# A change to a kernel

A Trainium2 kernel in raw Bass. Each change is traced through the code before it is run; then its result is given, and at the end why.

## The inputs

From the reference program:

~~~python
D_MODEL = 1024
BATCH = 1
SEQ = 512
DEPTH = 1
DEC_BATCH = 8
DEC_SEQ = 4
PAST_LEN = 256
PAGE_SIZE = 128
N_HEADS = 8
HEAD_DIM = 64
D_ATTN = N_HEADS * HEAD_DIM
D_RNN = 512
N_RG_BLOCKS = 8
RG_BLOCK = D_RNN // N_RG_BLOCKS
CONV_W = 4
RG_C = 8.0
MOBA_BLOCK = 256
MOBA_TOP_K = 3
NUM_BUCKETS = 32
MAX_DISTANCE = 128
D_FF = -(-8 * D_MODEL // (3 * 256)) * 256
D_IN = 3 * D_ATTN + 2 * D_RNN + 2 * D_MODEL
Q_CHUNK = 64
RMS_EPS = 1e-6
NEG_INF = -1e30
kernel_name = "hybrid_moba_rglru_decode_step"
_drawn_inputs = setup_inputs
def setup_inputs(seed: int = 0) -> dict:
    key = jax.random.key(seed)
    ks = jax.random.split(key, 32)
    nrm = lambda k, shape, s: jax.random.normal(k, shape, jnp.float32) * s
    n_pages = PAST_LEN // PAGE_SIZE
    used = DEC_BATCH * n_pages
    n_phys = used + max(1, used // 4)
    page_table = jax.random.permutation(ks[4], n_phys)[:used].reshape(DEC_BATCH, n_pages).astype(jnp.int32)
    a0 = jax.random.uniform(ks[17], (DEPTH, D_RNN), jnp.float32, 0.9, 0.999)
    s = a0 ** (1.0 / RG_C)
    rg_lambda = jnp.log(s) - jnp.log1p(-s)
    return {
        "x_prompt": nrm(ks[0], (BATCH, SEQ, D_MODEL), 1.0),
        "x_sample": nrm(ks[1], (DEC_BATCH, DEC_SEQ, D_MODEL), 1.0),
        "cache_k": nrm(ks[2], (DEPTH, n_phys, PAGE_SIZE, N_HEADS, HEAD_DIM), 1.0),
        "cache_v": nrm(ks[3], (DEPTH, n_phys, PAGE_SIZE, N_HEADS, HEAD_DIM), 1.0),
        "page_table": page_table,
        "state_conv": nrm(ks[5], (DEPTH, DEC_BATCH, CONV_W - 1, D_RNN), 1.0),
        "state_h": nrm(ks[6], (DEPTH, DEC_BATCH, D_RNN), 0.5),
        "norm_mix_pre": 1.0 + nrm(ks[7], (DEPTH, D_MODEL), 0.01),
        "norm_mix_post": 1.0 + nrm(ks[8], (DEPTH, D_MODEL), 0.01),
        "w_in": nrm(ks[9], (DEPTH, D_MODEL, D_IN), D_MODEL ** -0.5),
        "rel_bias": nrm(ks[10], (NUM_BUCKETS, N_HEADS), 0.5),
        "conv_w": nrm(ks[11], (DEPTH, CONV_W, D_RNN), 0.5),
        "conv_b": nrm(ks[12], (DEPTH, D_RNN), 0.01),
        "rg_w_r": nrm(ks[13], (DEPTH, N_RG_BLOCKS, RG_BLOCK, RG_BLOCK), RG_BLOCK ** -0.5),
        "rg_b_r": nrm(ks[14], (DEPTH, D_RNN), 0.01),
        "rg_w_i": nrm(ks[15], (DEPTH, N_RG_BLOCKS, RG_BLOCK, RG_BLOCK), RG_BLOCK ** -0.5),
        "rg_b_i": nrm(ks[16], (DEPTH, D_RNN), 0.01),
        "rg_lambda": rg_lambda,
        "w_proj_attn": nrm(ks[18], (DEPTH, D_ATTN, D_MODEL), D_ATTN ** -0.5),
        "w_proj_rnn": nrm(ks[19], (DEPTH, D_RNN, D_MODEL), D_RNN ** -0.5),
        "w_out": nrm(ks[20], (DEPTH, D_MODEL, D_MODEL), D_MODEL ** -0.5),
        "norm_ffn_pre": 1.0 + nrm(ks[21], (DEPTH, D_MODEL), 0.01),
        "norm_ffn_post": 1.0 + nrm(ks[22], (DEPTH, D_MODEL), 0.01),
        "w_gate_up": nrm(ks[23], (DEPTH, D_MODEL, 2 * D_FF), D_MODEL ** -0.5),
        "w_down": nrm(ks[24], (DEPTH, D_FF, D_MODEL), D_FF ** -0.5),
    }
def setup_inputs(seed=0):
    import zlib
    import numpy as np
    out = dict(_drawn_inputs(seed))
    spreads = {}
    factors = {'norm_mix_pre': 4.652,
     'norm_mix_post': 34.615,
     'rg_b_r': 43.017,
     'rg_b_i': 28.473,
     'norm_ffn_pre': 34.159,
     'norm_ffn_post': 61.061,
     'conv_b': 4.633}
    for name, (base, spread) in spreads.items():
        noise = np.random.default_rng([zlib.crc32(name.encode()), seed]).standard_normal(out[name].shape)
        drawn = base * np.exp(spread * noise) if base else spread * noise
        out[name] = __import__('jax').numpy.asarray(drawn.astype(out[name].dtype))
    for name, factor in factors.items():
        out[name] = (out[name] * factor).astype(out[name].dtype)
    return out
~~~

## The kernel

This version passes the check below. Parts that the changes do not touch are left out, as marked.

~~~python
import math
from contextlib import ExitStack
import numpy as np
import concourse.bass as bass
from concourse import mybir
F32 = mybir.dt.float32
F32R = mybir.dt.float32r
I32 = mybir.dt.int32
ALU = mybir.AluOpType
ACT = mybir.ActivationFunctionType
AP = bass.AP
P = 128
D = 1024
KD = D // P
SEQ = 512
DEC_B, DEC_T = 8, 4
TS = DEC_B * DEC_T
T = SEQ + TS
HT = T // 2
HEADS, DH = 8, 64
DA = HEADS * DH
PAIRS = DA // P
DR = 512
RGB = 64
CW = 4
# ... lines 26 to 30 left out
TT = SEQ // P
NB, MAXD = 32, 128
# ... lines 33 to 37 left out
RELW = 640
# ... lines 39 to 41 left out
Q_ORDER = (3, 2, 1, 0)
PT_W = 3 * (TT - 1) + TT
PT_USES = ((3, 0), (3, 1), (2, 0), (2, 1), (1, 2), (0, 2))
# ... lines 45 to 64 left out
DOWN_K = [8, 8, KF - 16]
SERIES = 9
# ... lines 67 to 77 left out
def program(nc, x_prompt, x_sample, cache_k, cache_v, page_table, state_conv, state_h,
# ... lines 79 to 84 left out
    dist_bias = nc.dram_tensor("dist_bias", (HEADS, RELW), F32, kind="Internal").ap()
# ... lines 86 to 100 left out
    xin_hi = put("xin_hi", [P, KD, T], F32R)
    xin_lo = put("xin_lo", [P, KD, T], F32R)
    ident = put("ident", [P, P])
    ones = put("ones", [P, P])
    prm = put("prm", [P, 56])
# ... lines 106 to 133 left out
    stT = put("stT", [P, PAIRS, 32])
    stcol = put("stcol", [P, PAIRS, 36])
    prm_it = put("prm_it", [P, 8])
    bd = put("bd", [P, 2, P])
    xp = put("xp", [P, SEQ + CW - 1])
    xps = put("xps", [P, DEC_B, DEC_T + CW - 1])
# ... lines 140 to 158 left out
    rel33 = put("rel33", [NB + 1, HEADS], where=w)
    bktab = put("bktab", [NB + 1, RELW], where=w)
    drow = put("drow", [HEADS, RELW], where=w)
    pages = put("pages", [1, DEC_B * NPG], I32, where=w)
    sp = [put(f"sp{i}", [P, 4], where=w) for i in range(6)]
# ... lines 164 to 263 left out
    with ExitStack() as ctx:
        def sem(name):
            return ctx.enter_context(nc.semaphore(name))
        ps = ctx.enter_context(nc.psum_tensor("ps", [P, 8, 512], F32))
# ... lines 268 to 276 left out
        rel_in = sem("rel_in")
# ... lines 278 to 280 left out
        dist_out = sem("dist_out")
        consts = sem("consts")
# ... lines 283 to 289 left out
        xt_lo = sem("xt_lo")
        small_T = sem("small_T")
        small_c = sem("small_c")
        sp_act = sem("sp_act")
        sp_dve = sem("sp_dve")
# ... lines 295 to 298 left out
        kv_out = sem("kv_out")
        it_ready = sem("it_ready")
        q_spread = sem("q_spread")
# ... lines 302 to 307 left out
        tp_free = sem("tp_free")
        mi_ready = sem("mi_ready")
        mi_free = sem("mi_free")
# ... lines 311 to 314 left out
        o_free = sem("o_free")
# ... lines 316 to 322 left out
        rg_done = sem("rg_done")
        st_saved = sem("st_saved")
# ... lines 325 to 327 left out
        mix_free = sem("mix_free")
# ... lines 329 to 435 left out
        def tile_of(buf, k, k0=0):
            flat = buf[:, :, :].rearrange("p k t -> p (k t)")
            return halves(flat[:, bass.ds(k * T + k0 * T, T)])
        SP_ABS = 3
# ... lines 440 to 442 left out
        def _(sp_):
            e = sp_
            wi = w_in[0].rearrange("(kt p) n -> p kt n", p=P)
# ... lines 446 to 450 left out
            def load(i, s, src, k=KD):
                e.wait_ge(lo_done, i + 1)
                for k0, k1 in ((0, 4), (4, k)):
                    e.dma_start(w_raw[s][:, k0:k1, :], src[:, k0:k1, :]).then_inc(w_in_slot[s], 16)
# ... lines 455 to 459 left out
            for i in range(2):
                load(i, i, wi[:, :, 512 * i:512 * i + P])
            e.wait_ge(page_in, 16)
            page = [e.value_load(pages[0:1, j:j + 1], min_val=0, max_val=n_phys - 1)
                    for j in range(DEC_B * NPG)]
            def load_pages(cache, dst, done, it, part):
                for j in range(8 * part, 8 * part + 8):
                    src = cache[0].rearrange("n t h d -> n t (h d)")[bass.ds(page[j], 1), :, bass.ds(it * P, P)]
# ... lines 468 to 480 stand in the diff
                        e.wait_ge(dist_out, 16)
                        e.dma_start(biasT[:, :, :], src).then_inc(bias_in, 16)
                        e.wait_ge(mi_free, it * 9 + 1)
                        for g, wrg in enumerate((rg_w_r, rg_w_i)):
                            for blk in range(2):
                                rows = slice(RGB * blk, RGB * blk + RGB)
                                e.dma_start(bd[rows, g, rows],
                                            wrg[0][bass.ds(it * 2 + blk, 1)].rearrange("o c d -> c (o d)")
                                            ).then_inc(bd_in, 16)
                    if j in (2, 3) and first:
# ... lines 491 to 494 left out
                e.wait_ge(mi_free, it * 9 + 4)
                for g, (op, os) in enumerate(((new_k_prompt, new_k_sample), (new_v_prompt, new_v_sample))):
                    dst = op[0, 0].rearrange("(tt p) h d -> p tt (h d)", p=P)[:, :, bass.ds(it * P, P)]
                    e.dma_start(dst, tok[:, g, 0:TT, :]).then_inc(kv_out, 16)
                    dst = os[0].rearrange("b t h d -> (b t) (h d)")[:, bass.ds(it * P, P)]
                    e.dma_start(dst, tok[0:TS, g, TT, :]).then_inc(kv_out, 16)
                if not last:
# ... lines 502 to 507 stand in the diff
            with e.Fori(1, PAIRS - 1) as it:
                iteration(it)
            iteration(PAIRS - 1, last=True)
            with e.Fori(0, GT_TAIL // 2) as n:
                for s in range(2):
                    load(n * 2 + (C_TAIL + s), s, wi[:, :, bass.ds(n * (2 * P) + 2560 + (PAIRS * GT_IT + s) * P, P)])
# ... lines 514 to 517 left out
            for i in range(KD):
                e.wait_ge(lo_done, C_MIX + i + 1)
                for k0, wp in ((0, wpa), (PAIRS, wpr)):
                    e.dma_start(w_raw[i % 2][:, k0:k0 + PAIRS, :], wp[:, :, i * P:i * P + P]).then_inc(w_in_slot[i % 2], 16)
# ... lines 522 to 553 left out
            def load_gu(col, s):
                g = wgu[:, :, bass.ds(col, P)]
                for k0 in (0, KQ):
                    e.dma_start(g_raw[s][:, k0:k0 + KQ, :], g[:, k0:k0 + KQ, :]).then_inc(g_raw_in[s], 16)
                e.dma_start(e_raw[s][:, 0:KQ, :], wgu[:, 0:KQ, bass.ds(col + DFF, P)]).then_inc(u1_in[s], 16)
            def load_u2(col, s):
                e.dma_start(u2_raw[s][:, :, :], wgu[:, KQ:KD, bass.ds(col + DFF, P)]).then_inc(u2_in[s], 16)
# ... lines 561 to 566 left out
            def load_down(m, c, s):
                k0 = sum(DOWN_K[:c])
# ... lines 569 to 590 left out
            e.wait_ge(kv_out, 64 * (PAIRS + 1))
# ... lines 592 to 594 left out
        def _(e):
            e.memset(ident[:, :], 0.0).then_inc(consts, 1)
            e.wait_ge(consts, 1)
            e.affine_select(out=ident[:, :], in_=ident[:, :], compare_op=ALU.not_equal, fill=1.0,
                            base=0, pattern=[[-1, P]], channel_multiplier=1).then_inc(consts, 1)
# ... lines 600 to 604 left out
            e.memset(rep8[:, :], 0.0).then_inc(consts, 1)
            e.wait_ge(consts, 3)
            rep = rep8[:, :].rearrange("p (b k) -> p b k", k=8)
            e.affine_select(out=rep, in_=rep, compare_op=ALU.not_equal, fill=1.0,
                            base=0, pattern=[[0, P // 8], [-1, 8]], channel_multiplier=1).then_inc(consts, 1)
            e.memset(mask_s[:, :], 0.0).then_inc(consts, 1)
            e.wait_ge(consts, 5)
            own = mask_s[:, PAST:KS].rearrange("p (j g t) -> p j g t", j=NJ, g=NG)
            e.affine_select(out=own, in_=own, compare_op=ALU.is_ge, fill=NEG,
                            base=0, pattern=[[-8, NJ], [-GR, NG], [0, DEC_T]], channel_multiplier=1).then_inc(consts, 1)
            e.wait_ge(consts, 6)
            e.affine_select(out=own, in_=own, compare_op=ALU.is_ge, fill=NEG,
                            base=7, pattern=[[8, NJ], [GR, NG], [0, DEC_T]], channel_multiplier=-1).then_inc(consts, 1)
            e.memset(q_bd[:, :, :], 0.0).then_inc(consts, 1)
            e.memset(q_all[:, :, :], 0.0).then_inc(consts, 1)
            e.memset(bd[:, :, :], 0.0).then_inc(consts, 1)
            e.memset(xp[:, 0:CW - 1], 0.0).then_inc(consts, 1)
            e.memset(xc[:, :], 0.0).then_inc(consts, 1)
            e.wait_ge(dist_out, 16)
            for h in range(2):
                rows = slice(4 * h, 4 * h + 4)
                e.dma_start(bias8_rev[rows, :, DEC_T:DEC_T + PAST], AP(dist_bias.tensor, h * RELW + 128, [[1, 4], [2 * RELW, PAIRS], [1, PAST]])
                            ).then_inc(bias8_in, 16)
                e.dma_start(bias8_rev[rows, :, 0:DEC_T],
                            AP(dist_bias.tensor, h * RELW + 124, [[1, 4], [2 * RELW, PAIRS], [1, DEC_T]])).then_inc(bias8_in, 16)
            e.wait_ge(bias8_in, 64)
            e.tensor_copy(bias8[0:8, :, 0:PAST], bias8_rev[0:8, :, DEC_T:DEC_T + PAST][:, :, ::-1]).then_inc(consts, 1)
            for b in range(DEC_B):
# ... lines 633 to 649 stand in the diff
                        src = bt(qT[rows, SEQ:T])[:, NG * j:NG * j + NG, :]
                        cols = slice(8 * j + 4 * h, 8 * j + 4 * h + DEC_T)
# ... lines 652 to 661 stand in the diff
                e.wait_ge(tile_free[0], it * 4 + 4)
                e.tensor_tensor(gp[:, :], gb[:, :], gb[:, :], ALU.mult).then_inc(gelu_step, 1)
                count = e.to_reg(it * 3 + 1)
                e.wait_ge(consts, 12)
                e.wait_ge(gelu_step, count)
                e.tensor_scalar(gp[:, :], gp[:, :], GELU_C2, GELU_C1, ALU.mult, ALU.add).then_inc(gelu_step, 1)
                e.wait_ge(gelu_step, it * 3 + 2)
                e.tensor_tensor(gp[:, :], gp[:, :], gb[:, :], ALU.mult).then_inc(gelu_step, 1)
                count = e.to_reg(it * 12 + 9)
                e.wait_ge(small_c, 6)
                e.wait_ge(rg_step, count)
                e.tensor_copy(stcol[:, bass.ds(it, 1), 27:28], sq[:, SEQ - 1:SEQ])
                e.tensor_copy(stcol[:, bass.ds(it, 1), 28:36],
                              sq[:, SEQ:EXT].rearrange("p (b k) -> p b k", b=DEC_B)[:, :, DEC_T]
                              ).then_inc(st_saved, 1)
            e.wait_ge(rg_done, PAIRS + 1)
# ... lines 678 to 710 left out
        def _(e):
            def steps(s, bank, xh, xl, ks, first, last, ready=None, base=1, hs=(0, 1), w=None):
                wh, wl = w or (w_hi[s], w_lo[s])
                for kw, kx in ks:
                    if ready is not None:
                        e.wait_ge(ready, kx + base)
                    for wt, xt in ((wh, xh), (wh, xl), (wl, xh)):
                        for h in hs:
                            mm = e.matmul(ps[:, bank + h, 0:HT], wt[:, kw, :], xt[:, kx, h * HT:h * HT + HT],
                                          start=first and wt is wh and xt is xh,
                                          stop=last and (kw, kx) == ks[-1] and wt is wl)
                    first = False
                return mm
            def split_ready(i):
                e.wait_ge(lo_done, i + 3)
            e.wait_ge(consts, 2)
            def x_T(tt):
                e.wait_ge(xs_done, tt + 1)
                rows = P if tt < TT else TS
                for hf in range(2 if tt < TT else 1):
                    f = 2 * tt + hf
                    if f >= 4:
                        e.wait_ge(xt_lo, f - 3)
                    kts = range(4 * hf, 4 * hf + 4) if tt < TT else range(KD)
                    for n, kt in enumerate(kts):
# ... lines 736 to 761 stand in the diff
                def mi_wait(use):
                    e.wait_ge(mi_free, it * 9 + (use + 1))
                def cache_T(f):
                    if f == 0:
                        e.wait_ge(kc_in, it * 256 + 256)
                    tp_wait(f)
                    for n in range(4):
                        mm = e.transpose(ps[:, T_BANK, n * P:n * P + P], kc[:, 4 * f + n, :], ident[:, :])
                    mm.then_inc(tp_ready, 1)
                def scores_s():
                    e.wait_ge(q_spread, it + 1)
                    e.wait_ge(consts, 12 + 1 + DEC_B)
# ... lines 774 to 784 left out
                def scores(qt):
                    if qt == Q_ORDER[0]:
                        e.wait_ge(logits_done, it * 9 + 2)
                        e.wait_ge(o_free, it + 1)
# ... lines 789 to 795 left out
                def probs_T(n):
                    qt, hs = PT_USES[n]
                    both = hs == 2
                    e.wait_ge(scaled, it * 8 + (unit(qt, 1 if both else hs) + 1))
# ... lines 800 to 805 left out
                def probs_T_s():
                    e.wait_ge(consts, 2)
# ... lines 808 to 812 left out
                def values():
                    e.wait_ge(tp_free, it * TP_IT + (TP_IT + 1))
# ... lines 815 to 846 left out
                    e.transpose(ps[0:TS, M_BANK, P:2 * P], vT[:, SEQ:T], ident[:, :]).then_inc(mi_ready, 1)
                def rg(g, h):
                    if g == 0 and h == 0:
                        e.wait_ge(conv_step, it * 8 + 8)
                        e.wait_ge(bd_in, it * 64 + 64)
# ... lines 852 to 858 stand in the diff
                begin(3); scores(3); part(3, 0, 2); probs_T_s(); part(3, 2, 5)
                tok_prompt(0, vT, 0, 3); probs_T(0); part(3, 5, 8)
                begin(4); tok_sample(); probs_T(1); scores(2); part(4, 0, 3); tok_prompt(2, kT, 1, 2); part(4, 3, 5)
                values_s(); probs_T(2); part(4, 5, 8)
                begin(5); out_s_T(); probs_T(3); scores(1); part(5, 0, 3)
# ... lines 864 to 875 stand in the diff
            mm.then_inc(st_ready, 1)
            e.wait_ge(o_free, PAIRS + 1)
            e.wait_ge(rg_done, PAIRS + 1)
            e.wait_ge(logits_done, 9 * PAIRS + 1)
            e.wait_ge(tp_free, TP_IT * PAIRS + 1)
# ... lines 881 to 883 left out
            with e.Fori(0, KD // 2) as n:
                for s in range(2):
                    split_ready(n * 2 + (C_MIX + s))
                    e.wait_ge(mix_free, n * 2 + (s + 1))
                    steps(s, 4 * s, ocat_hi, ocat_lo, [(k, k) for k in range(PAIRS)], True, True)
                    steps(s, 4 * s + 2, ocat_hi, ocat_lo, [(k, k) for k in range(PAIRS, 2 * PAIRS)], True, True
# ... lines 890 to 927 left out
            e.wait_ge(mix_free, KD + 1)
# ... lines 929 to 939 left out
            e.wait_ge(mix_free, KD + 2)
# ... lines 941 to 1029 left out
            def down_steps(c, odd, ks, first, last):
                wh, wl = w_hi[(odd + c) % 2], w_lo[(odd + c) % 2]
                k0 = sum(DOWN_K[:c])
                for k in ks:
                    e.wait_ge(hid_l, k0 + k + 1)
# ... lines 1035 to 1076 left out
        def _(e):
            def hi(i, i2, s, k=KD, to=None, free=None, count=1):
                e.wait_ge(w_in_slot[s], i2 * 32 + 32)
                e.wait_ge(tile_done, i + 1 if free is None else free)
                e.activation((to or w_hi[s])[:, 0:k, :], w_raw[s][:, 0:k, :], ACT.Copy).then_inc(hi_done, count)
            e.dma_start(g_row[:, :], AP(norm_mix_pre.tensor, 0, [[0, P], [1, D]])).then_inc(g_in, 16)
            e.dma_start(bktab[:, :], bucket_of).then_inc(rel_in, 16)
            e.wait_ge(sp_dve, 1)
            e.dma_start(rel33[0:NB, :], rel_bias).then_inc(rel_in, 16)
            e.wait_ge(consts_v, 3)
            e.activation(ycol[:, 0:1], eps_col[:, :], ACT.Sqrt)
            def x_rms(tt):
                rows = P if tt < TT else TS
                e.wait_ge(x_in[tt], 16)
                e.activation(x_sq[0:rows, :], x_tok[0:rows, tt, :], ACT.Square,
                             accum_out=ssum[0:rows, tt:tt + 1]).then_inc(sq_sum, 1)
                e.wait_ge(sq_sum, tt + 1)
                e.activation(rstd_x[0:rows, tt:tt + 1], ssum[0:rows, tt:tt + 1], ACT.Sqrt,
                             bias=eps_col[0:rows, :], scale=1.0 / D).then_inc(std_x, 1)
            def x_hi(tt):
                for hf in range(2 if tt < TT else 1):
                    f = 2 * tt + hf
# ... lines 1099 to 1113 stand in the diff
                    e.wait_ge(tile_done, it * TILES_IT + (j + 3))
                def gate(j):
                    done(j)
                    dst = gates[:, :, :].rearrange("p k t -> p (k t)")[:, bass.ds(it * (GT_IT * T) + (j - 5) * T, T)]
                    e.activation(halves(dst), two(j % 2), ACT.Tanh, scale=0.5).then_inc(tile_free[j % 2], 1)
                def cache_copy(f):
                    e.wait_ge(tp_ready, it * TP_IT + (f + 1))
                    e.activation(kcT[:, 2 * f:2 * f + 2, :], ps[:, T_BANK, :].rearrange("p (b k) -> p b k", b=2),
                                 ACT.Copy).then_inc(tp_free, 1)
                def exp_s():
                    e.wait_ge(logits_done, it * 9 + 2)
                    e.activation(lgt_s[:, :], lgt_s[:, :], ACT.Exp, bias=nmax[:, 0:1], scale=-1.0, accum_out=den[:, 0:1]).then_inc(exp_done, 1)
# ... lines 1126 to 1131 left out
                def probs_copy(n):
                    qt, hs = PT_USES[n]
                    e.wait_ge(tp_ready, it * TP_IT + (5 + n + 1))
                    if hs == 2:
                        src = ps[:, T_BANK, 0:2 * (qt + 1) * P].rearrange("p (h k c) -> p h k c", h=2, c=P)
                        e.activation(prT_of(qt, slice(0, 2)), src, ACT.Copy).then_inc(tp_free, 1)
                    else:
                        src = ps[:, T_BANK, 0:(qt + 1) * P].rearrange("p (k c) -> p k c", c=P)
                        e.activation(prT_of(qt, hs), src, ACT.Copy).then_inc(tp_free, 1)
                def rg_gate(use, dst):
                    g, h = divmod(use - 5, 2)
                    e.wait_ge(mi_ready, it * 9 + (use + 1))
                    e.activation(dst[:, EH * h:EH * h + EH], ps[:, M_BANK, 0:EH], ACT.Tanh, bias=prm_it[:, 5 + g:6 + g],
                                 scale=0.5).then_inc(mi_free, 1)
                next_hi(0); cache_copy(0)
                next_hi(1)
                done(0)
# ... lines 1149 to 1154 stand in the diff
                e.activation(halves(vT[:, :]), two(0), ACT.Copy).then_inc(tile_free[0], 1)
                e.wait_ge(tp_ready, it * TP_IT + 5)
                e.activation(prT_s[:, 0:NPG, :], ps[:, T_BANK, 0:NPG * P].rearrange("p (n r) -> p n r", n=NPG), ACT.Copy)
                e.activation(prT_s[0:TS, NPG, :], ps[0:TS, T_BANK, NPG * P:(NPG + 1) * P], ACT.Copy).then_inc(tp_free, 1)
                exp(3, 0); exp(3, 1); probs_copy(0)
# ... lines 1160 to 1162 left out
                e.activation(tok[:, 0, 0:TT, :], ps[:, M_BANK, :].rearrange("p (tt c) -> p tt c", c=P), ACT.Copy
                             ).then_inc(mi_free, 1)
                e.wait_ge(mi_ready, it * 9 + 4)
                e.activation(o_s[:, :], ps[:, M_BANK, 0:NJ * P], ACT.Copy).then_inc(mi_free, 1)
# ... lines 1167 to 1181 left out
                e.activation(th[:, :], th[:, :], ACT.Tanh, bias=prm_it[:, 7:8], scale=prm_it[:, 7:8]).then_inc(th_done, 1)
# ... lines 1183 to 1187 left out
                gate(6)
                e.wait_ge(th_done, it + 1)
                e.activation(sq[:, :], th[:, :], ACT.Sqrt, bias=tiny_col[:, :]).then_inc(sq_done, 1)
                e.wait_ge(pv_done, it + 1)
                e.activation(ocat_hi[:, bass.ds(it, 1), 0:SEQ], ps[:, O_BANK, :], ACT.Copy).then_inc(o_hi, 1)
# ... lines 1193 to 1198 stand in the diff
                    hi(i + 1, n + (C_TAIL + s + 1) // 2, 1 - s)
                    e.wait_ge(tile_done, i + 3)
                    dst = gates[:, :, :].rearrange("p k t -> p (k t)")[:, bass.ds(n * (2 * T) + (PAIRS * GT_IT + s) * T, T)]
                    e.activation(halves(dst), two(s), ACT.Tanh, scale=0.5).then_inc(tile_free[s], 1)
            def out_hi(k):
# ... lines 1204 to 1211 left out
            for i in range(KD):
# ... lines 1213 to 1216 left out
                e.activation(halves(xin_hi[:, i, :]), halves(ma[s][:, :]), ACT.Copy, scale=0.5).then_inc(mix_hi, 1)
# ... lines 1218 to 1231 left out
            def o_root(j):
                u = UNITS[j]
                if u == TT:
                    e.wait_ge(os_sum, 1)
                    e.activation(o_std[:, TT:TT + 1], ps[:, 3, 0:1], ACT.Sqrt, bias=eps_col[:, :], scale=1.0 / D).then_inc(os_rt, 1)
                else:
                    e.wait_ge(o_sq, u + 1)
                    e.activation(o_std[:, u:u + 1], o_ss[:, u:u + 1], ACT.Sqrt, bias=eps_col[:, :], scale=1.0 / D).then_inc(o_rt, 1)
# ... lines 1240 to 1246 left out
            def x1_root(j):
                u = UNITS[j]
                if u == TT:
                    e.wait_ge(os_sum, 2)
                    e.activation(x_std[:, TT:TT + 1], ps[:, 3, 1:2], ACT.Sqrt, bias=eps_col[:, :], scale=1.0 / D).then_inc(os_rt, 1)
                else:
                    e.wait_ge(x1_sq, u + 1)
                    e.activation(x_std[:, u:u + 1], x_ss[:, u:u + 1], ACT.Sqrt, bias=eps_col[:, :], scale=1.0 / D).then_inc(x1_rt, 1)
# ... lines 1255 to 1400 left out
            def y_last(m, s):
# ... lines 1402 to 1405 left out
                e.activation(halves(yg[s][:, :]), two(D_PAIR[s]), ACT.Identity, scale=prm[:, m + 48:m + 49]).then_inc(y_free, 1)
            def y_copy(m):
                e.wait_ge(yt_ready, m + 1)
                e.activation(ytok[:, 0:TT, bass.ds(m * P, P)], ps[:, 4, :].rearrange("p (tt c) -> p tt c", c=P), ACT.Copy)
                e.activation(ytok[0:TS, TT, bass.ds(m * P, P)], ps[0:TS, 5, 0:P], ACT.Copy).then_inc(yt_free, 1)
# ... lines 1411 to 1425 left out
            with e.Fori(0, (KD - 2) // 2) as n:
# ... lines 1427 to 1432 left out
            e.wait_ge(yn_ready, 1)
            e.activation(ycol[:, 0:TT], ps[:, 6, 0:TT], ACT.Sqrt, bias=eps_col[:, :], scale=1.0 / D)
            e.activation(ycol[0:TS, TT:TT + 1], ps[0:TS, 6, TT:TT + 1], ACT.Sqrt, bias=eps_col[0:TS, :], scale=1.0 / D
                         ).then_inc(ycol_step, 1)
# ... lines 1437 to 1443 stand in the diff
                wh, wl = w or (w_hi[s], w_lo[s])
                e.wait_ge(hi_done, i + 1)
                e.tensor_tensor(wl[:, 0:k, :], w_raw[s][:, 0:k, :], wh[:, 0:k, :].bitcast(F32), ALU.subtract
                                ).then_inc(lo_done, count)
            e.memset(rel33[:, :], NEG).then_inc(sp_dve, 1)
# ... lines 1449 to 1452 left out
            def x_norm(tt):
                rows = slice(0, P if tt < TT else TS)
                e.wait_ge(std_x, tt + 1)
                e.reciprocal(rstd_x[rows, tt:tt + 1], rstd_x[rows, tt:tt + 1]).then_inc(rx_done, 1)
                e.wait_ge(rx_done, tt + 1)
                e.scalar_tensor_tensor(x_tok[rows, tt, :], x_tok[rows, tt, :], rstd_x[rows, tt:tt + 1], g_row[rows, :],
                                       ALU.mult, ALU.mult).then_inc(xs_done, 1)
            def x_lo(tt):
                for hf in range(2 if tt < TT else 1):
                    f = 2 * tt + hf
# ... lines 1463 to 1509 stand in the diff
                    e.wait_ge(tp_ready, it * TP_IT + (f + 1))
                    e.tensor_copy(kcT[:, 2 * f:2 * f + 2, :], ps[:, T_BANK, :].rearrange("p (b k) -> p b k", b=2)
                                  ).then_inc(tp_free, 1)
                def logits(qt, h):
                    u, n = unit(qt, h), (qt + 1) * P
                    if h == 0:
                        count = e.to_reg(it * 5 + (Q_ORDER.index(qt) + 2))
                        e.wait_ge(bias_in, 16)
                        e.wait_ge(s_ready, count)
                    e.tensor_tensor_reduce(lgt[:, h, 0:n], ps[:, SCORE_BANK[h], 0:n], biasT[:, h, 0:n][:, ::-1], -1.0, BIG,
                                           ALU.add, ALU.min, nmax[:, u + 1:u + 2]).then_inc(logits_done, 1)
                def scale(qt, h):
                    u, n = unit(qt, h), (qt + 1) * P
                    e.wait_ge(exp_done, it * 9 + (u + 2))
                    e.reciprocal(rden[:, u + 1:u + 2], den[:, u + 1:u + 2]).then_inc(rden_done, 1)
                    e.wait_ge(rden_done, it * 9 + (u + 2))
                    e.tensor_scalar(lgt[:, h, 0:n], lgt[:, h, 0:n], rden[:, u + 1:u + 2], None, ALU.mult
# ... lines 1527 to 1529 left out
                def rg_wait(step):
                    e.wait_ge(rg_step, it * 12 + step)
                next_lo(0); cache_copy(1)
                next_lo(1); cache_copy(3)
# ... lines 1534 to 1539 stand in the diff
                e.tensor_tensor_reduce(lgt_s[:, :], ps[:, S_BANK, 0:KS], mask_s[:, :], -1.0, BIG,
                                       ALU.add, ALU.min, nmax[:, 0:1]).then_inc(logits_done, 1)
                e.wait_ge(exp_done, it * 9 + 1)
                e.reciprocal(rden[:, 0:1], den[:, 0:1]).then_inc(rden_done, 1)
                e.wait_ge(rden_done, it * 9 + 1)
                e.tensor_scalar(lgt_s[:, :], lgt_s[:, :], rden[:, 0:1], None, ALU.mult
# ... lines 1546 to 1549 left out
                scale(3, 0); scale(3, 1)
                e.wait_ge(mi_ready, it * 9 + 1)
                e.wait_ge(kv_out, it * 64 + 64)
                e.tensor_copy(tok[:, 1, 0:TT, :], ps[:, M_BANK, :].rearrange("p (tt c) -> p tt c", c=P)).then_inc(mi_free, 1)
                e.wait_ge(mi_ready, it * 9 + 2)
                e.tensor_copy(tok[0:TS, :, TT, :], ps[0:TS, M_BANK, 0:2 * P].rearrange("p (g c) -> p g c", g=2)
                              ).then_inc(mi_free, 1)
                e.wait_ge(tile_done, it * TILES_IT + 6)
                e.wait_ge(it_ready, it + 1)
                e.tensor_copy(xp[:, CW - 1:CW - 1 + HT], ps[:, 2, 0:HT])
                e.tensor_copy(xp[:, CW - 1 + HT:CW - 1 + SEQ], ps[:, 3, 0:SEQ - HT])
                e.tensor_copy(xps[:, :, CW - 1:CW - 1 + DEC_T], bt(ps[:, 3, SEQ - HT:HT])).then_inc(tile_free[1], 1)
# ... lines 1562 to 1579 left out
                for h in range(2):
                    last = e.tensor_tensor(sample_cols(ocat_lo, it, h), sample_rows(h), sample_cols(ocat_hi, it, h).bitcast(F32),
                                           ALU.subtract)
                last.then_inc(mi_free, 1)
# ... lines 1584 to 1602 left out
                rg(7, e.tensor_tensor(ti[:, :], ti[:, :], sq[:, :], ALU.mult))
                rg_wait(7)
                rg(8, e.tensor_copy(resets[1], stT[:, bass.ds(it, 1), 24:32].rearrange("p o b -> p b o")))
                rg_wait(8)
                rg(9, e.tensor_tensor_scan(sq[:, :], aa[:, :], ti[:, :], 0.0, ALU.mult, ALU.add))
                e.wait_ge(tg_done, it + 1)
                rg(10, e.scalar_tensor_tensor(gp[:, :], gp[:, :], 1.0, gb[:, :], ALU.add, ALU.mult))
                rg_wait(10)
                rg(11, e.scalar_tensor_tensor(dd[:, 0:SEQ], sq[:, 0:SEQ], 0.5, gp[:, 0:SEQ], ALU.mult, ALU.mult))
                rg(12, e.scalar_tensor_tensor(bt(dd[:, SEQ:T]),
                                              sq[:, SEQ:EXT].rearrange("p (b k) -> p b k", b=DEC_B)[:, :, 1:1 + DEC_T], 0.5,
                                              bt(gp[:, SEQ:T]), ALU.mult, ALU.mult))
                e.wait_ge(o_hi, it + 1)
                e.tensor_tensor(ocat_lo[:, bass.ds(it, 1), 0:SEQ], ps[:, O_BANK, :],
                                ocat_hi[:, bass.ds(it, 1), 0:SEQ].bitcast(F32), ALU.subtract).then_inc(o_free, 1)
# ... lines 1618 to 1623 stand in the diff
            e.wait_ge(st_ready, 1)
            e.tensor_copy(st_out[:, :], ps[0:36, M_BANK, :]).then_inc(st_copied, 1)
            e.wait_ge(kv_out, 64 * (PAIRS + 1))
            def out_lo(k):
                e.wait_ge(wo_h, K_ORDER.index(k) + 1)
                e.tensor_tensor(wo_lo[k][:, :], wo_raw[k][:, :], wo_hi[k][:, :].bitcast(F32), ALU.subtract).then_inc(wo_l, 1)
            for i in range(KD):
                s = i % 2
                if i < KD - 1:
                    lo(C_MIX + i + 1, 1 - s)
                e.wait_ge(tile_done, C_MIX + i + 3)
                for g, dst in ((0, ma[s]), (1, mr[s])):
                    last = e.scalar_tensor_tensor(halves(dst[:, :]), halves(gates[:, i + KD * g, :]), 1.0, two(2 * s + g),
                                                  ALU.add, ALU.mult)
                last.then_inc(mix_free, 1)
                e.wait_ge(mix_free, i + 3)
                e.tensor_tensor(ma[s][:, :], ma[s][:, :], mr[s][:, :], ALU.add).then_inc(mix_sum, 1)
# ... lines 1641 to 1643 left out
                e.tensor_scalar(ms[:, i, :], ma[s][:, SEQ:T], 0.5, None, ALU.mult).then_inc(ms_done, 1)
                e.wait_ge(mix_hi, i + 1)
                e.scalar_tensor_tensor(halves(xin_lo[:, i, :]), halves(ma[s][:, :]), 0.5, halves(xin_hi[:, i, :]).bitcast(F32),
                                       ALU.mult, ALU.subtract).then_inc(mix_lo, 1)
            for k in (0, 1, 6, 7):
                out_lo(k)
            def x1_rows(j):
# ... lines 1651 to 1656 left out
                e.reciprocal(o_rstd[:, col], o_std[:, col]).then_inc(o_inv, 1)
                e.wait_ge(o_inv, j + 1)
                if u == TT:
# ... lines 1660 to 1663 left out
                    e.tensor_tensor(xs[:, :], xs[:, :], ts_buf[:, :], ALU.add).then_inc(x1_done, 1)
# ... lines 1665 to 1672 left out
                e.tensor_tensor(x_ring[u % 2][:, :], x_ring[u % 2][:, :], t_buf[u % 2][:, :], ALU.add).then_inc(x1_done, 1)
            def f_rows(j):
# ... lines 1675 to 1680 left out
                e.reciprocal(x_rstd[:, col], x_std[:, col]).then_inc(x1_inv, 1)
                e.wait_ge(x1_inv, j + 1)
                x, g, f = (xs, gs_ffn, ts_buf) if u == TT else (x_ring[u % 2], g_ffn, t_buf[u % 2])
                e.scalar_tensor_tensor(f[:, :], x[:, :], x_rstd[:, col], g[:, :], ALU.mult, ALU.mult).then_inc(f_done, 1)
            def f_low(j):
                u = UNITS[j]
                e.wait_ge(f_hi, j + 1)
                for h in parts(u):
                    last = e.tensor_tensor(unit_cols(u, xq_lo[:, 0:4, :, :], h), unit_cols(u, raw_b, h),
# ... lines 1690 to 1695 left out
            def ffn_product(m):
# ... lines 1697 to 1700 left out
                e.tensor_tensor(halves(hid[:, m, :]), halves(ft[:, :]), two(2 * m + 1), ALU.mult).then_inc(hid_done, 1)
            def t_sums():
# ... lines 1703 to 1708 left out
                e.scalar_tensor_tensor(t2, t1, -1.0, x22, ALU.mult, ALU.subtract).then_inc(xq_sum, 1)
                e.wait_ge(xq_sum, 2)
                e.scalar_tensor_tensor(t4, t2, -1.0, x21, ALU.mult, ALU.subtract).then_inc(xq_sum, 1)
# ... lines 1712 to 1897 left out
~~~

## The check

Each version is built for the chip and then run in the instruction-level simulator with its race detector on. The run must end, and the outputs must be finite and agree with the reference within bounds. A version can fail by a data race, a semaphore race, a deadlock, NaN or inf, wrong values, a read of memory that it has not written, or a refusal by the build. The simulator fills memory that was never written with NaN and refuses most reads of bytes that still belong to an earlier tile. The race detector takes semaphore waits and drains, with what follows from them, as order. Queue order serves between TensorE's matmuls and transposes, except in the row-tile case below; on another engine it does not order a compute instruction's write after an earlier compute instruction's read, whatever the distance. It also counts as data races, when nothing orders them, two engines on one PSUM bank and 32-partition quadrant, reads included; two matmuls from different row tiles of one tiling mode into one bank and quadrant; and two Pool instructions in which different Q7 cores both read or both write the same 16 partitions, the cores being counted from each operand's start partition. A wait on an engine's compute instruction covers its earlier compute instructions. Most reads of SBUF or PSUM bytes last written under another tensor's name are refused, padding included.

## Change 1, to the kernel above

~~~diff
--- before.py
+++ after.py
@@ -468,13 +468,13 @@
                     e.dma_start(dst[:, j, :], src.rearrange("o t c -> t (o c)")).then_inc(done, 16)
             def iteration(it, first=False, last=False):
                 for j in range(TILES_IT):
-                    if first and j < 2:
+                    if first and j < 3:
                         pass
                     elif j < 5:
                         load(it * TILES_IT + j, j % 2, wi[:, :, bass.ds(it * P + 512 * j, P)])
                     else:
                         load(it * TILES_IT + j, j % 2, wi[:, :, bass.ds(it * (GT_IT * P) + 2560 + (j - 5) * P, P)])
-                    if j == 1:
+                    if j == (3 if first else 1):
                         e.wait_ge(consts, 12)
                         e.wait_ge(logits_done, it * 9 + 1)
                         src = AP(dist_bias.tensor, it * (2 * RELW), [[1, P], [RELW, 2], [1, SEQ]])
@@ -502,6 +502,7 @@
                     e.wait_ge(mi_ready, it * 9 + 4)
                     load_pages(cache_v, vc, vc_in, it + 1, 0)
                     load_pages(cache_v, vc, vc_in, it + 1, 1)
+            load(2, 0, wi[:, :, 2 * 512:2 * 512 + P])
             for part in range(2):
                 load_pages(cache_k, kc, kc_in, 0, part)
             iteration(0, first=True)
@@ -633,17 +634,10 @@
                 e.tensor_copy(bias8[0:8, :, PAST + b * DEC_T:PAST + (b + 1) * DEC_T], bias8_rev[0:8, :, 0:DEC_T][:, :, ::-1]
                               ).then_inc(consts, 1)
             with e.Fori(0, PAIRS) as it:
-                count = e.to_reg(it + 1)
-                e.wait_ge(small_c, 6)
-                e.wait_ge(rg_done, count)
-                e.tensor_copy(prm_it[:, :], prm[:, 0:32].rearrange("p (c f) -> p c f", f=PAIRS)[:, :, bass.ds(it, 1)])
-                e.tensor_copy(xps[:, :, 0:CW - 1],
-                              stT[:, bass.ds(it, 1), 0:24].rearrange("p o (b j) -> p (o b) j", b=DEC_B)
-                              ).then_inc(it_ready, 1)
                 count = e.to_reg(it * 4 + 2)
-                e.wait_ge(consts, 12)
+                e.wait_ge(consts, 12 + 1 + DEC_B)
                 e.wait_ge(tile_free[0], count)
-                e.wait_ge(it_ready, it + 1)
+                e.wait_ge(st_saved, it + 1)
                 for h in range(2):
                     rows = slice(DH * h, DH * h + DH)
                     for j in range(NJ):
@@ -652,10 +646,18 @@
                         e.tensor_copy(q_all[rows, :, cols], src)
                         last = e.tensor_copy(q_bd[rows, NG * j:NG * j + NG, cols], src)
                 last.then_inc(q_spread, 1)
+                count = e.to_reg(it + 1)
+                e.wait_ge(small_c, 6)
+                e.wait_ge(rg_done, count)
+                e.wait_ge(q_spread, it + 1)
+                e.tensor_copy(prm_it[:, :], prm[:, 0:32].rearrange("p (c f) -> p c f", f=PAIRS)[:, :, bass.ds(it, 1)])
+                e.tensor_copy(xps[:, :, 0:CW - 1],
+                              stT[:, bass.ds(it, 1), 0:24].rearrange("p o (b j) -> p (o b) j", b=DEC_B)
+                              ).then_inc(it_ready, 1)
                 count = e.to_reg(it * 4 + 3)
                 e.wait_ge(consts, 12)
                 e.wait_ge(tile_free[1], count)
-                e.wait_ge(q_spread, it + 1)
+                e.wait_ge(it_ready, it + 1)
                 e.tensor_copy(stcol[:, bass.ds(it, 1), 0:3], xp[:, SEQ:SEQ + 3])
                 e.tensor_copy(stcol[:, bass.ds(it, 1), 3:27].rearrange("p o (b j) -> p (o b) j", b=DEC_B),
                               xps[:, :, DEC_T:DEC_T + 3])
@@ -736,26 +738,27 @@
                         mm = e.transpose(ps[:, 4 + f % 4, n * rows:(n + 1) * rows],
                                          x_tok[0:rows, tt, kt * P:kt * P + P], ident[0:rows, 0:rows])
                     mm.then_inc(xt_ready, 1)
-            for tt in range(TT + 1):
-                x_T(tt)
+            e.wait_ge(rel_in, 32)
+            e.matmul(ps[0:HEADS, 3, 0:512], rel33[:, :], bktab[:, 0:512], start=True, stop=True)
+            e.matmul(ps[0:HEADS, 2, 192:192 + RELW - 512], rel33[:, :], bktab[:, 512:RELW], start=True,
+                     stop=True).then_inc(small_T, 1)
+            x_T(0)
+            x_T(1)
             e.wait_ge(par_in, 160)
             e.transpose(ps[:, 2, 0:56], prow[:, :], ident[0:56, 0:56]).then_inc(small_T, 1)
             for f in range(PAIRS):
                 mm = e.transpose(ps[:, 2, 64 + 32 * f:96 + 32 * f], strow[:, f * P:f * P + P], ident[0:32, 0:32])
             mm.then_inc(small_T, 1)
-            e.wait_ge(rel_in, 32)
-            e.matmul(ps[0:HEADS, 3, 0:512], rel33[:, :], bktab[:, 0:512], start=True, stop=True)
-            e.matmul(ps[0:HEADS, 2, 192:192 + RELW - 512], rel33[:, :], bktab[:, 512:RELW], start=True,
-                     stop=True).then_inc(small_T, 1)
-            e.wait_ge(xt_lo, 9)
-            with e.Fori(0, PAIRS) as it:
+            x_T(2)
+            e.wait_ge(xt_lo, 6)
+            def heads(it, first=False):
                 i0 = it * TILES_IT
                 def begin(j):
                     split_ready(i0 + j)
                     e.wait_ge(tile_free[j % 2], it * 4 + (j // 2 + 1))
-                def part(j, k0, k1):
-                    mm = steps(j % 2, 2 * (j % 2), xin_hi, xin_lo, [(k, k) for k in range(k0, k1)], k0 == 0, k1 == KD)
-                    if k1 == KD:
+                def part(j, k0, k1, hs=(0, 1)):
+                    mm = steps(j % 2, 2 * (j % 2), xin_hi, xin_lo, [(k, k) for k in range(k0, k1)], k0 == 0, k1 == KD, hs=hs)
+                    if k1 == KD and 1 in hs:
                         mm.then_inc(tile_done, 1)
                 def tp_wait(use):
                     e.wait_ge(tp_free, it * TP_IT + (use + 1))
@@ -852,7 +855,15 @@
                     mi_wait(5 + 2 * g + h)
                     e.matmul(ps[:, M_BANK, 0:EH], bd[:, g, :], xc[:, EH * h:EH * h + EH], start=True,
                              stop=True).then_inc(mi_ready, 1)
-                begin(0); part(0, 0, 4); cache_T(0); part(0, 4, 8)
+                begin(0)
+                if first:
+                    part(0, 0, 8, hs=(0,))
+                    x_T(3)
+                    x_T(4)
+                    e.wait_ge(xt_lo, 9)
+                    part(0, 0, 8, hs=(1,)); cache_T(0)
+                else:
+                    part(0, 0, 4); cache_T(0); part(0, 4, 8)
                 e.wait_ge(small_c, 4)
                 begin(1); cache_T(1); part(1, 0, 4); cache_T(2); part(1, 4, 8)
                 begin(2); cache_T(3); part(2, 0, 5); scores_s(); part(2, 5, 8)
@@ -864,12 +875,15 @@
                 rg(0, 0); part(5, 3, 5); rg(0, 1); probs_T(4); scores(0); part(5, 5, 8)
                 begin(6); rg(1, 0); part(6, 0, 3); rg(1, 1); probs_T(5); part(6, 3, 8)
                 begin(7); values(); part(7, 0, 8)
+            heads(0, first=True)
+            with e.Fori(1, PAIRS - 1) as it:
+                heads(it)
             with e.Fori(0, GT_TAIL // 2) as n:
                 for s in range(2):
                     split_ready(n * 2 + (C_TAIL + s))
                     e.wait_ge(tile_free[s], n + (4 * PAIRS + 1))
                     steps(s, 2 * s, xin_hi, xin_lo, [(k, k) for k in range(KD)], True, True).then_inc(tile_done, 1)
-            e.wait_ge(st_saved, PAIRS)
+            e.wait_ge(st_saved, PAIRS + 1)
             e.wait_ge(mi_free, 9 * PAIRS + 1)
             for f in range(PAIRS):
                 mm = e.transpose(ps[0:36, M_BANK, f * P:f * P + P], stcol[:, f, :], ident[:, :])
@@ -1099,15 +1113,15 @@
                     e.wait_ge(xt_ready, f + 1)
                     dst, src = x_fill(xin_hi, tt, hf, f)
                     e.activation(dst, src, ACT.Copy).then_inc(xt_hi, 1)
-            x_rms(0); x_rms(1); x_rms(2); x_hi(0)
-            x_rms(3); x_hi(1); x_rms(4)
+            x_rms(0); x_rms(1); x_rms(2)
+            e.wait_ge(small_c, 2)
+            e.dma_start(dist_bias, drow[:, :]).then_inc(dist_out, 16)
+            x_hi(0)
             hi(0, 0, 0)
-            x_hi(2); x_hi(3); x_hi(4)
-            e.wait_ge(sp_dve, SP_ABS)
-            e.activation(sp[2][:, :], sp[1][:, :], ACT.Exp, scale=-1.0).then_inc(sp_act, 1)
-            e.wait_ge(small_c, 4)
-            e.dma_start(dist_bias, drow[:, :]).then_inc(dist_out, 16)
-            with e.Fori(0, PAIRS) as it:
+            x_hi(1); x_hi(2)
+            x_rms(3); x_rms(4)
+            x_hi(3); x_hi(4)
+            def heads(it, first=False):
                 def next_hi(j):
                     hi(it * TILES_IT + (j + 1), it * 4 + (j + 1) // 2, (j + 1) % 2)
                 def done(j):
@@ -1149,6 +1163,9 @@
                 e.activation(halves(qT[:, :]), two(0), ACT.Copy, scale=DH ** -0.5).then_inc(tile_free[0], 1)
                 cache_copy(2)
                 next_hi(2)
+                if first:
+                    e.wait_ge(sp_dve, SP_ABS)
+                    e.activation(sp[2][:, :], sp[1][:, :], ACT.Exp, scale=-1.0).then_inc(sp_act, 1)
                 exp_s()
                 next_hi(3)
                 done(2)
@@ -1193,6 +1210,9 @@
                 gate(7)
                 e.wait_ge(rg_step, it * 12 + 12)
                 e.activation(ocat_hi[:, bass.ds(it + PAIRS, 1), :], dd[:, 0:T], ACT.Copy).then_inc(orn_hi, 1)
+            heads(0, first=True)
+            with e.Fori(1, PAIRS - 1) as it:
+                heads(it)
             with e.Fori(0, GT_TAIL // 2) as n:
                 for s in range(2):
                     i = n * 2 + (C_TAIL + s)
@@ -1437,7 +1457,7 @@
         @block.vector
         def _(e):
             for sem_, n in ((lo_done, 2), (tile_done, 2), (tile_free[0], 1), (tile_free[1], 1), (logits_done, 1),
-                            (tp_free, 1), (mi_free, 1), (o_free, 1), (rg_done, 1), (kv_out, 64), (mix_free, 2),
+                            (tp_free, 1), (mi_free, 1), (o_free, 1), (rg_done, 1), (kv_out, 64), (st_saved, 1), (mix_free, 2),
                             (y_free, 2), (ysq_used, 1), (yt_free, 1), (silu2, 2), (uh1_done, 2), (gh1_done, 2)):
                 e.sem_inc(sem_, n)
             def lo(i, s, k=KD, w=None, count=1):
@@ -1463,47 +1483,49 @@
                     e.wait_ge(xt_hi, f + 1)
                     dst, src = x_fill(xin_lo, tt, hf, f)
                     e.tensor_tensor(dst, src, x_fill(xin_hi, tt, hf, f)[0].bitcast(F32), ALU.subtract).then_inc(xt_lo, 1)
+            e.wait_ge(small_T, 1)
+            e.tensor_copy(drow[:, 0:512], ps[0:HEADS, 3, 0:512]).then_inc(small_c, 1)
+            e.tensor_copy(drow[:, 512:RELW], ps[0:HEADS, 2, 192:192 + RELW - 512]).then_inc(small_c, 1)
             x_norm(0)
             x_norm(1)
+            x_norm(2)
             x_lo(0)
-            x_norm(2)
+            lo(0, 0)
             x_lo(1)
+            x_lo(2)
             x_norm(3)
-            x_lo(2)
             x_norm(4)
-            lo(0, 0)
+            e.wait_ge(small_T, 3)
+            e.tensor_copy(prm[:, :], ps[:, 2, 0:56]).then_inc(small_c, 1)
+            e.tensor_copy(stT[:, :, :], ps[:, 2, 64:64 + P].rearrange("p (f r) -> p f r", f=PAIRS)).then_inc(small_c, 1)
             x_lo(3)
             x_lo(4)
-            e.wait_ge(small_T, 3)
-            e.tensor_copy(drow[:, 0:512], ps[0:HEADS, 3, 0:512]).then_inc(small_c, 1)
-            e.tensor_copy(drow[:, 512:RELW], ps[0:HEADS, 2, 192:192 + RELW - 512]).then_inc(small_c, 1)
-            e.tensor_copy(prm[:, :], ps[:, 2, 0:56]).then_inc(small_c, 1)
-            e.tensor_copy(stT[:, :, :], ps[:, 2, 64:64 + P].rearrange("p (f r) -> p f r", f=PAIRS)).then_inc(small_c, 1)
-            e.wait_ge(small_c, 4)
-            e.tensor_scalar(prm[:, 20:28], prm[:, 20:28], 0.5, None, ALU.mult).then_inc(small_c, 1)
-            nl, la, y, mx, z, z2 = (b[:, :] for b in sp)
-            e.tensor_scalar(nl, prm[:, 28:32], -1.0, None, ALU.mult).then_inc(sp_dve, 1)
-            e.wait_ge(sp_dve, 2)
-            e.tensor_tensor(la, nl, prm[:, 28:32], ALU.max).then_inc(sp_dve, 1)
-            e.tensor_scalar(mx, nl, 0.0, None, ALU.max).then_inc(sp_dve, 1)
-            e.wait_ge(sp_act, 1)
-            e.tensor_scalar(z, y, 2.0, None, ALU.add).then_inc(sp_dve, 1)
-            e.wait_ge(sp_dve, 5)
-            e.reciprocal(z, z).then_inc(sp_dve, 1)
-            e.wait_ge(sp_dve, 6)
-            e.tensor_tensor(z, y, z, ALU.mult).then_inc(sp_dve, 1)
-            e.wait_ge(sp_dve, 7)
-            e.tensor_tensor(z2, z, z, ALU.mult).then_inc(sp_dve, 1)
-            e.wait_ge(sp_dve, 8)
-            e.tensor_scalar(nl, z2, 1.0 / (2 * SERIES + 1), None, ALU.mult).then_inc(sp_dve, 1)
-            for k in range(SERIES - 1, -1, -1):
-                e.wait_ge(sp_dve, 8 + SERIES - k)
-                e.scalar_tensor_tensor(nl, nl, 1.0 / (2 * k + 1), z2 if k else z, ALU.add, ALU.mult).then_inc(sp_dve, 1)
-            e.wait_ge(sp_dve, 9 + SERIES)
-            e.scalar_tensor_tensor(nl, nl, 2.0, mx, ALU.mult, ALU.add).then_inc(sp_dve, 1)
-            e.wait_ge(sp_dve, 10 + SERIES)
-            e.tensor_scalar(prm[:, 28:32], nl, 2.0, None, ALU.mult).then_inc(small_c, 1)
-            with e.Fori(0, PAIRS) as it:
+            def softplus():
+                e.wait_ge(small_c, 4)
+                e.tensor_scalar(prm[:, 20:28], prm[:, 20:28], 0.5, None, ALU.mult).then_inc(small_c, 1)
+                nl, la, y, mx, z, z2 = (b[:, :] for b in sp)
+                e.tensor_scalar(nl, prm[:, 28:32], -1.0, None, ALU.mult).then_inc(sp_dve, 1)
+                e.wait_ge(sp_dve, 2)
+                e.tensor_tensor(la, nl, prm[:, 28:32], ALU.max).then_inc(sp_dve, 1)
+                e.tensor_scalar(mx, nl, 0.0, None, ALU.max).then_inc(sp_dve, 1)
+                e.wait_ge(sp_act, 1)
+                e.tensor_scalar(z, y, 2.0, None, ALU.add).then_inc(sp_dve, 1)
+                e.wait_ge(sp_dve, 5)
+                e.reciprocal(z, z).then_inc(sp_dve, 1)
+                e.wait_ge(sp_dve, 6)
+                e.tensor_tensor(z, y, z, ALU.mult).then_inc(sp_dve, 1)
+                e.wait_ge(sp_dve, 7)
+                e.tensor_tensor(z2, z, z, ALU.mult).then_inc(sp_dve, 1)
+                e.wait_ge(sp_dve, 8)
+                e.tensor_scalar(nl, z2, 1.0 / (2 * SERIES + 1), None, ALU.mult).then_inc(sp_dve, 1)
+                for k in range(SERIES - 1, -1, -1):
+                    e.wait_ge(sp_dve, 8 + SERIES - k)
+                    e.scalar_tensor_tensor(nl, nl, 1.0 / (2 * k + 1), z2 if k else z, ALU.add, ALU.mult).then_inc(sp_dve, 1)
+                e.wait_ge(sp_dve, 9 + SERIES)
+                e.scalar_tensor_tensor(nl, nl, 2.0, mx, ALU.mult, ALU.add).then_inc(sp_dve, 1)
+                e.wait_ge(sp_dve, 10 + SERIES)
+                e.tensor_scalar(prm[:, 28:32], nl, 2.0, None, ALU.mult).then_inc(small_c, 1)
+            def heads(it, first=False):
                 def next_lo(j):
                     lo(it * TILES_IT + (j + 1), (j + 1) % 2)
                 def cache_copy(f):
@@ -1534,6 +1556,8 @@
                 next_lo(2)
                 e.wait_ge(tile_done, it * TILES_IT + 4)
                 e.tensor_copy(halves(kT[:, :]), two(1)).then_inc(tile_free[1], 1)
+                if first:
+                    softplus()
                 count = e.to_reg(it * 5 + 1)
                 e.wait_ge(consts, 7)
                 e.wait_ge(s_ready, count)
@@ -1618,6 +1642,9 @@
                 e.wait_ge(orn_hi, it + 1)
                 e.tensor_tensor(ocat_lo[:, bass.ds(it + PAIRS, 1), :], dd[:, 0:T],
                                 ocat_hi[:, bass.ds(it + PAIRS, 1), :].bitcast(F32), ALU.subtract).then_inc(rg_done, 1)
+            heads(0, first=True)
+            with e.Fori(1, PAIRS - 1) as it:
+                heads(it)
             with e.Fori(0, GT_TAIL // 2) as n:
                 for s in range(2):
                     lo(n * 2 + (C_TAIL + s + 1), 1 - s)
~~~

### Trace

**Step 1. Hunks in order.**
- SP `iteration`: with `first`, j=0..2 skip `load`. The bias, `bd` block moves from j=1 to j=3. `load(2, 0, ...)` is issued before the K pages.
- Pool loop: the `q_all`/`q_bd` fill moves ahead of `prm_it`/`xps`. It waits `st_saved >= it + 1`, `it_ready` then waits `q_spread`, and `stcol` waits `it_ready`.
- PE prologue: the `rel33`/`bktab` matmuls (banks 3, 2) go first, then `x_T(0)`, `x_T(1)`, parameter transposes in bank 2, `x_T(2)`. The pair loop becomes `heads`; pair 0 computes half 0, then `x_T(3)`, `x_T(4)`, then half 1.
- PE calls: `heads(0, first=True)`, then `Fori(1, PAIRS - 1)`; the `st_saved` final wait is raised by 1.
- ACT prologue: `dist_bias` DMA earlier, `x_rms`/`x_hi` order changed, softplus `Exp` inside pair 0; same loop calls.
- DVE: `st_saved` seeded with 1, `drow` copies first (`small_c` 1, 2), parameter copies after `small_T` 3, softplus in pair 0; same loop calls.

**Step 2. SP start.** PAIRS = 512/128 = 4. `load(2, 0)` waits `lo_done >= 3`, which is seed 2 plus `lo(0, 0)`. DVE's `lo(0, 0)` follows `hi(0, 0, 0)` and `x_lo(0)`, neither of which needs the K pages. At j=3, `load(3, 1)` waits `lo_done >= 4`, met by `lo(1)` from `next_lo(0)`. Then `consts` 12, `logits_done >= 1` (seed) and `dist_out` 16 follow. Loads of tiles 0, 1, 2, 3 are each issued once. No cycle here.

**Step 3. Bank 2 between `drow` and the parameter transposes.** DVE reads `ps[0:HEADS, 2, 192:...]` after `small_T >= 1`, and PE later writes `ps[:, 2, 0:56]` with no wait on `small_c`. Could they collide in quadrant 0? PE runs `x_T(0)` in between, whose first line waits `xs_done >= 1`. That increment is on DVE's `x_norm(0)`, issued after both `drow` copies, and a wait on a compute instruction covers the engine's earlier compute instructions. `e.wait_ge(xs_done, tt + 1)` closes it.

**Step 4. Prologue fills.** Fill f uses bank 4 + f%4.
- `x_T(2)` has f=4, 5 and waits `xt_lo` 1, 2. `x_T(3)` has f=6, 7 and waits 3, 4. `x_T(4)` has f=8 and waits 5. Each names the DVE read of the same bank's old fill, which itself waited for ACT's `xt_hi`.
- ACT's `x_rms(3)` follows `x_hi(2)`, which needs `xt_ready` 6 from `x_T(2)`. That needs `xs_done` 3 from `x_norm(2)` and the third `std_x`, already issued. No cycle.
- Half 0 reads tokens 0..271. `e.wait_ge(xt_lo, 6)` covers tokens 0..383. Half 1 waits `xt_lo` 9.
- DVE waits `small_T >= 3` after `x_lo(2)`. PE reaches it after `x_T(1)`. `small_c` 4 is waited before `part(1, ...)` writes bank 2, as printed.

**Step 5. Softplus.** DVE's `softplus` follows the `kT` copy. Its `sp_dve` reaches 3 after `mx`, ACT then runs `Exp`, and `sp_act` 1 releases DVE. ACT reaches `Exp` after `next_hi(2)`, which needs nothing from softplus. Pool's `prm_it` waits `small_c` 6, the final scaling. The `sp` buffers are placed `where=w`; the line defining `w` and its neighbours is left out, so whether their longer life meets another buffer cannot be read.

**Step 6. Pool.** For it=0, `st_saved` seed 1 meets `it + 1`. For it=1 it needs 2, from Pool's own last `stcol` copy, which waited `rg_step >= 9`. DVE reached that after reading the sample scores of pair 0, so PE's reads of `q_all` are done before the refill. The `st_saved` final value should be 1 + 4 = 5, matching `PAIRS + 1`. The fill order is sound while four pairs run.

**Step 7. How many pairs run?** The new calls are `heads(0, first=True)` and `with e.Fori(1, PAIRS - 1) as it: heads(it)`. Is the second argument a count or an exclusive end? `Fori(0, PAIRS)` fits both. SP's unchanged code decides: `iteration(0, first=True)`, `Fori(1, PAIRS - 1)`, then `iteration(PAIRS - 1, last=True)`. As a count it would give it=1, 2, 3. Trip 3 with `last` false would then call `load_pages(cache_v, vc, vc_in, it + 1, 0)` with columns 4·128 onward of a 512-wide row, and pair 3 would repeat. So the end is exclusive: trips 1 and 2. SP adds pair 3 explicitly; PE, ACT and DVE have no such call. They run pairs 0, 1, 2 and go to the tail. Pair 3 is missing on all three.

**Step 8. Counters after pair 2.** Each pair has 8 tiles (`begin(0)` to `begin(7)`), and C_TAIL is the first index after 4 pairs, 32 by the tile sequence.
- DVE has run `lo` for tiles 0..24: `lo_done` = 2 + 25 = 27. ACT: `hi_done` = 25. `tile_done` = 2 + 24 = 26. `tile_free[0]` = 1 + 12 = 13. `rg_done` = 4.
- PE tail, n=0, s=0: `split_ready(32)` waits `lo_done >= 35`. It stands at 27.
- DVE tail: `lo(33, 1)` waits `hi_done >= 34`. It stands at 25.
- ACT tail: `hi(33, 16, 1)` waits `w_in_slot[1] >= 16*32 + 32 = 544`. SP in pair 3 loads tile 24 (`lo_done` 25), 25 (26), 26 (27), then tile 27 waits for 28. Slot 1 has received the odd tiles 1..25, 13·32 = 416.
- Pool it=3 waits `tile_free[0] >= 14`, at 13.

**Step 9. Can anything release them?** `lo_done` rises only through DVE, which needs `hi_done` from ACT, which needs SP's loads, which need `lo_done` 28. PE is needed for nothing that breaks this ring. Even a different C_TAIL would leave PE's later `e.wait_ge(rg_done, PAIRS + 1)` asking 5 of a semaphore that stops at 4, since only `heads` on DVE increments it.

**Step 10. Weighing.** The reordered prologue, bank 2, the fills and the Pool exchange close on printed waits. The unseen placement of `sp` remains a possibility but shows no fault in printed lines. The dropped last pair is certain on every schedule: all five queues should stop after pair 2, with no output written. The forecast is a deadlock.

Verdict before the run: it deadlocks (chance of passing: 3 in 100).

### Result

The version deadlocked.

~~~text
DeadlockException: Deadlock detected!
simulate(): machine quiescent with 6 timeline(s) still parked — deadlock:
  Core 0: DVE waits for ACT, ACT waits for SP, SP waits for DVE.
  The program has branches, so an instruction said to be still to come may never run.
  Core 0: DVE is stuck at I-6032 (TensorTensor, kernel.py:1466): hi_done (Sem102) is 25 and must be >= 34. ACT I-4929 (Activation, kernel.py:1095) would add 1, but comes 1 instruction after I-6730, where ACT is stuck; 24 more instructions would add to it.
  Core 0: ACT is stuck at I-6730 (FusedRegOps, just before kernel.py:1095): w_slot1 (Sem101) is 416 and must be >= 544. SP I-889 (DMACopy, kernel.py:454) would add 16, but SP is stuck at it; 31 more instructions would add to it.
  Core 0: SP is stuck at I-889 (DMACopy, kernel.py:454): lo_done (Sem103) is 27 and must be >= 28. DVE I-6032 (TensorTensor, kernel.py:1466) would add 1, but DVE is stuck at it; 24 more instructions would add to it.
  Core 0: PE is stuck at I-2679 (RegisterAlu, just before kernel.py:721): lo_done (Sem103) is 27 and must be >= 35. DVE I-6032 (TensorTensor, kernel.py:1466) would add 1, but DVE is stuck at it; 24 more instructions would add to it.
  Core 0: PL is stuck at I-1277 (RegisterAlu, just before kernel.py:646): tile_free0 (Sem105) is 13 and must be >= 14. ACT I-4941 (Activation, kernel.py:1222) would add 1, but comes 4 instructions after I-6730, where ACT is stuck.
~~~

## Trying a fix

Steps 7 and 8 found it: `Fori(1, PAIRS - 1)` omits pair 3 on PE, ACT and DVE. Hence `hi_done` 25 against 34, `w_slot1` 416 against 544 and `lo_done` 27 against 28. A repair must run `heads(3)` on all three; ending each loop at `PAIRS` suffices.

~~~diff
--- before.py
+++ after.py
@@ -877,5 +877,5 @@
                 begin(7); values(); part(7, 0, 8)
             heads(0, first=True)
-            with e.Fori(1, PAIRS - 1) as it:
+            with e.Fori(1, PAIRS) as it:
                 heads(it)
             with e.Fori(0, GT_TAIL // 2) as n:
@@ -1212,5 +1212,5 @@
                 e.activation(ocat_hi[:, bass.ds(it + PAIRS, 1), :], dd[:, 0:T], ACT.Copy).then_inc(orn_hi, 1)
             heads(0, first=True)
-            with e.Fori(1, PAIRS - 1) as it:
+            with e.Fori(1, PAIRS) as it:
                 heads(it)
             with e.Fori(0, GT_TAIL // 2) as n:
@@ -1644,5 +1644,5 @@
                                 ocat_hi[:, bass.ds(it + PAIRS, 1), :].bitcast(F32), ALU.subtract).then_inc(rg_done, 1)
             heads(0, first=True)
-            with e.Fori(1, PAIRS - 1) as it:
+            with e.Fori(1, PAIRS) as it:
                 heads(it)
             with e.Fori(0, GT_TAIL // 2) as n:
~~~

With the exclusive end at `PAIRS`, all three engines run pairs 1, 2 and 3 after pair 0. The tail then finds `lo_done` at 35 and `hi_done` at 33 before its own splits, `rg_done` reaches 5 and `st_saved` reaches 5. SP and Pool already run four pairs. No buffer is added. The remaining risk is a race or a placement clash of the longer-lived `sp` buffers, which the deadlock could have hidden. Chance of passing: 86 in 100.

The patched version passed the check.

The pass confirms that ending the three loops at `PAIRS` cures the fault. All four pairs now run, and the early loads, the reordered prologue and the split pair 0 stay, so nothing of the change is given up. The run also shows no clash of the longer-lived `sp` buffers. It tested the three edits together, on these inputs, and the patched version was not run on a chip. No other place needs mending.

## Why change 1 failed

The rule is that `Fori` has an exclusive end, as SP's own `iteration(PAIRS - 1, last=True)` after the same range shows. Before the change, `Fori(0, PAIRS)` on PE, ACT and DVE covered every pair.

A chip would likely hang too (not run): these waits can never be met, and the Trainium skill's page on debugging hangs lists unsatisfiable semaphore waits as a usual cause.

The trace in hindsight. The verdict before the run was right, and by the real cause. Step 7 decided it, and step 8's counts hold.

Step 5 is false in "Its `sp_dve` reaches 3 after `mx`". The `rel33` memset gives 1, `nl` 2, `la` 3 and `mx` 4, so `SP_ABS` is met at `la`.

Step 10 is false in "with no output written". SP issued the `new_k_prompt`, `new_k_sample`, `new_v_prompt` and `new_v_sample` copies for pairs 0 to 2. DVE's pair 2 wait for `kv_out` 192, with 64 seeded, shows that those of pairs 0 and 1 landed.

Step 8 inferred 32 for the left-out `C_TAIL`, and the deadlock message settles it. Step 5's doubt about the placement of `sp` rested on left-out lines. The failing run left it open, and the patched version passed without such a fault.

To carry over. When a loop's first trip is peeled on several engines, list the trips each engine runs, including any separate last call. A bound copied from an engine that peels its last trip too drops that trip on the others.
